# A change to a kernel

A Trainium2 kernel in raw Bass. Each change is traced through the code before it is run; then its result is given, and at the end why.

## The inputs

From the reference program:

~~~python
D_MODEL = 2048
BATCH = 1
SEQ = 256
DEPTH = 2
GRID_W = 64
N_MIXERS = 2
HEAD_DIM = 128
A_HEADS = 16
A_KV_HEADS = 4
ROPE_THETA = 10000.0
A_Q_BLOCK = 128
A_QKV_WIDTH = (A_HEADS + 2 * A_KV_HEADS) * HEAD_DIM
B_GROUPS = ((128, 1), (512, 4), (2048, 16))
B_HEADS_PER_GROUP = 8
B_Q_BLOCK = 64
B_WIDTH = len(B_GROUPS) * B_HEADS_PER_GROUP * HEAD_DIM
B_QKV_WIDTH = 3 * B_WIDTH
REL_BUCKETS = 32
REL_MAX_DISTANCE = 1024
D_FF = 5632
CONV_WIDTH = 3
EPS = 1e-6
NEG_INF = -1e30
N_A_LAYERS = (DEPTH + 1) // 2
N_B_LAYERS = DEPTH // 2
N_MIXERS_2 = 4
GROUP_WIDTH = D_MODEL // N_MIXERS_2
MIX_WIDTH = N_MIXERS_2 * GROUP_WIDTH
N_HEADS = GROUP_WIDTH // HEAD_DIM
Q_BLOCK = 128
RMS_EPS = 1e-6
NEG_INF_2 = -1e30
CMP_LEN = 32
CMP_STRIDE = 16
CMP_HIDDEN = HEAD_DIM
SEL_LEN = 64
SEL_TOPN = 16
WINDOW = 512
FORCED_BONUS = 1e6
MLA_Q_RANK = 384
MLA_KV_RANK = 128
MLA_NOPE = 128
MLA_ROPE = 64
MLA_V = 128
IN_WIDTH = sum(width for _, width in IN_SPLITS)
_drawn_inputs = setup_inputs
def setup_inputs(seed=0):
    out = dict(first_inputs(seed))
    for name, value in second_inputs(seed + 1).items():
        if name != "x":
            out[name + "_2"] = value
    return out
def setup_inputs(seed=0):
    import zlib
    import numpy as np
    out = dict(_drawn_inputs(seed))
    spreads = {}
    factors = {'a_q_gain': 8.0,
     'a_k_gain': 8.0,
     'mix_norm': 6.259,
     'conv_b': 3.063,
     'post_norm_g_2': 2.674,
     'nsa_cmp_pos_k_2': 55.004,
     'nsa_cmp_pos_v_2': 7.559,
     'mla_q_norm_g_2': 8.0,
     'mla_kv_norm_g_2': 8.0}
    for name, (base, spread) in spreads.items():
        noise = np.random.default_rng([zlib.crc32(name.encode()), seed]).standard_normal(out[name].shape)
        drawn = base * np.exp(spread * noise) if base else spread * noise
        out[name] = jnp.asarray(drawn.astype(out[name].dtype))
    for name, factor in factors.items():
        out[name] = (out[name] * factor).astype(out[name].dtype)
    return out
~~~

## The kernel

This version passes the check below. Parts that the changes do not touch are left out, as marked.

~~~python
from contextlib import ExitStack
import concourse.bass as bass
import numpy as np
from concourse import mybir
F32 = mybir.dt.float32
F32R = mybir.dt.float32r
ALU = mybir.AluOpType
ACT = mybir.ActivationFunctionType
AX_X = mybir.AxisListType.X
P = 128
TB = 2
S = TB * P
D = 2048
KT = D // P
FF = 5632
FFC = FF // P
# ... lines 17 to 23 left out
B_HEADS, B_GROUPS = 8, 3
H2 = 4
# ... lines 26 to 32 stand in the diff
        self.units = 4 if kind == "tok" else 2
SB0, NSA0, FOX0, MLA0 = 0, 2048, 3852, 5904
# ... lines 35 to 47 left out
CHUNKS = 34
M0, R0, F0, O0 = 18, 30, 46, 66
OUT_ORDER = (1, 3, 0, 2)
def chunk_columns():
    cols = [None] * CHUNKS
    for it in HYBRID_ITEMS:
# ... lines 54 to 59 stand in the diff
        return m[k0 * P:(k0 + nk) * P, c0:c0 + nc_].rearrange("(k p) n -> p k n", p=P)
    def by_column_group(m, k0, nk, widths):
# ... lines 62 to 66 left out
    def ffn(layer):
        done = 0
        for part in FFN_PARTS:
            for j in range(part // 2):
# ... lines 71 to 80 stand in the diff
    ffn(0)
    for half in range(2):
        for pair in range(2):
# ... lines 84 to 88 left out
        for cg in range(4):
# ... lines 90 to 92 left out
    for layer in range(2):
# ... lines 94 to 97 left out
        for pair in range(2):
# ... lines 99 to 104 left out
def make_core(nc, w, ctx):
    c = Core()
    c.nc, c.w = nc, w
    c.units = weight_units(w)
    c.u0 = 0
    c.stages = 0
    c.sems = ExitStack()
    def sb(name, shape, dt=F32):
        return ctx.enter_context(nc.sbuf_tensor(name, shape, dt))
    c.psum = ctx.enter_context(nc.psum_tensor("bank", [P, 8, 512], F32))
    c.bank = [c.psum[:, i, :] for i in range(8)]
    c.raw, c.low = [], []
# ... lines 117 to 119 left out
    c.high = [sb(f"high{i}", [P, UNIT], F32R) for i in range(SPLIT)]
# ... lines 121 to 123 left out
    c.spare = nc.alloc_sbuf_tensor_at("spare", [P, 2 * KT * S], F32, offset=nc.sbuf_base - 8 * KT * S)
    c.yh = sb("y_high", [P, KT, S], F32R)
    c.yl = sb("y_low", [P, KT, S], F32R)
# ... lines 127 to 133 stand in the diff
    c.small = [sb(f"small{i}", [P, 68]) for i in range(2)]
    c.arrived = [ctx.enter_context(nc.semaphore(f"w_arrived{i}")) for i in range(RAW)]
    c.w_high = ctx.enter_context(nc.semaphore("w_high"))
    c.w_low = ctx.enter_context(nc.semaphore("w_low"))
# ... lines 138 to 142 left out
    c.w_used = ctx.enter_context(nc.semaphore("w_used"))
    c.ssq = sb("sum_squares", [P, 2, TB, 4])
    c.stat = sb("token_stat", [P, 6, TB])
    c.row = sb("token_row", [P, S])
# ... lines 147 to 176 left out
def split_view(c, u):
    k, n = c.units[u].shape[1], c.units[u].shape[2]
    return [t[:, 0:k * n].rearrange("p (k n) -> p k n", k=k) for t in (c.high[u % SPLIT], c.low[u % RAW])]
# ... lines 180 to 182 left out
def three(pe, out, lh, ll, rh, rl, start, stop, skip=False):
    pe.matmul(out, lh, rh, start=start, stop=False, skip_group_check=skip)
    pe.matmul(out, lh, rl, start=False, stop=False, skip_group_check=skip)
    return pe.matmul(out, ll, rh, start=False, stop=stop, skip_group_check=skip)
# ... lines 187 to 193 left out
def stage(c):
# ... lines 195 to 197 left out
    def sb(name, shape, dt=F32):
        return st.enter_context(c.nc.sbuf_tensor(tag + name, shape, dt))
    before, c.sems = c.sems, ExitStack()
# ... lines 201 to 205 left out
    def sem(name):
        sems.append(c.sems.enter_context(c.nc.semaphore(tag + name)))
# ... lines 208 to 219 left out
class Boundary:
    def __init__(self, c, gain_col, late, kind="add"):
        self.c, self.gain_col, self.late, self.kind = c, gain_col, late, kind
        self.n = len(c.boundaries)
        self.taken0, self.squared0, self.inverted0 = (sum(v) for v in zip((0, 0, 0), *[b.totals() for b in c.boundaries]))
        c.boundaries.append(self)
        self.unit = [None] * 4
        self.fg, self.gp, self.o = [None] * 4, [None] * 4, None
# ... lines 228 to 238 left out
    def take(self, dve, g):
        c = self.c
        dve.wait_ge(c.w_used, self.unit[g] + 1)
        for t in range(TB):
            dve.tensor_tensor(self.cols(t, g), self.bank(g, t), self.cols(t, g), ALU.add).then_inc(c.x_taken, 1)
    def take_gained(self, dve, g):
        c = self.c
        dve.wait_ge(c.w_used, self.unit[g] + 1)
        for t in range(TB):
            dve.tensor_tensor(self.o[:, t, g * 512:(g + 1) * 512], self.bank(g, t), self.gp[g], ALU.mult).then_inc(c.x_taken, 1)
    def square_sums(self, act, g):
        c = self.c
        act.wait_ge(c.x_taken, self.taken0 + 2 * (g + 1))
        for t in range(TB):
            act.activation(self.bank(g, t), self.bank(g, t), ACT.Square, accum_out=c.ssq[:, 1, t, g:g + 1]).then_inc(c.o_squared, 1)
    def update(self, dve, g):
        c = self.c
        for t in range(TB):
            dve.scalar_tensor_tensor(out=self.cols(t, g), in0=self.o[:, t, g * 512:(g + 1) * 512], scalar=c.stat[:, 5, t:t + 1],
# ... lines 258 to 279 stand in the diff
            pe.wait_ge(c.x_taken, self.taken0 + 2 * (g + 1))
        if self.kind == "post":
            pe.wait_ge(c.o_squared, 8 * self.posts() + 2 * (g + 1))
        for k in range(4):
            for t in range(TB):
                ins = pe.transpose(self.bank(g, k // 2)[:, k % 2 * S + t * P:k % 2 * S + (t + 1) * P],
                                   c.x[:, t, (4 * g + k) * P:(4 * g + k + 1) * P], c.ident[:, :])
        ins.then_inc(c.x_turned, 1)
    def posts(self):
        return sum(b.kind in ("post", "end") for b in self.c.boundaries[0:self.n])
    def high(self, act, g):
        c = self.c
        act.wait_ge(c.x_turned, 4 * self.n + g + 1)
        for k in range(4):
            kt = 4 * g + k
            ins = act.activation(c.hh[:, kt, :], self.bank(g, k // 2)[:, k % 2 * S:(k % 2 + 1) * S], ACT.Copy,
                                 scale=c.gain[:, self.gain_col + kt:self.gain_col + kt + 1])
            if k % 2:
                ins.then_inc(c.h_high, 1)
    def low(self, dve, g):
        c = self.c
        for k in range(4):
            kt = 4 * g + k
            if k % 2 == 0:
                dve.wait_ge(c.h_high, 8 * self.n + 2 * g + k // 2 + 1)
            ins = dve.scalar_tensor_tensor(out=c.hl[:, kt, :], in0=self.bank(g, k // 2)[:, k % 2 * S:(k % 2 + 1) * S],
                                           scalar=c.gain[:, self.gain_col + kt:self.gain_col + kt + 1],
                                           in1=c.hh[:, kt, :].bitcast(F32), op0=ALU.mult, op1=ALU.subtract)
# ... lines 308 to 314 stand in the diff
                out = c.y[:, (2 * g + t) * 512:(2 * g + t + 1) * 512]
            elif self.kind == "post":
                out = self.o[:, t, g * 512:(g + 1) * 512]
            act.activation(out, self.cols(t, g), ACT.Square, accum_out=c.ssq[:, 0, t, g:g + 1]).then_inc(c.x_squared, 1)
    def await_chunks(self, pe, kt):
        pe.wait_ge(self.c.h_low, 4 * self.n + kt // 4 + 1)
# ... lines 321 to 330 left out
    def stats(self, dve):
        c = self.c
        dve.wait_ge(c.x_squared, self.squared0 + self.totals()[1])
        if self.kind != "final":
            self.invert(dve, self.sums(dve, 0), 1.0 / D, c.stat[:, 1, :]).then_inc(c.r_inverted, 1)
            return
        after, ahead = self.sums(dve, 0), self.sums(dve, 1)
# ... lines 338 to 359 left out
    def take_row(self, act):
        c = self.c
        act.wait_ge(c.row_made, self.rows() + 1)
        act.activation(c.row[:, :], c.bank[0][:, 0:S], ACT.Copy).then_inc(c.row_ready, 1)
    def rows(self):
        return sum(b.kind != "load" for b in self.c.boundaries[0:self.n])
    def await_row(self, eng):
        eng.wait_ge(self.c.row_ready, self.rows() + 1)
    def enter_pe(self, pe, s):
        if self.kind == "post":
            if s == 0:
                self.turn(pe, 0)
                self.turn(pe, 1)
            elif s < 3:
                self.turn(pe, s + 1)
# ... lines 375 to 382 stand in the diff
        if self.kind == "post":
# ... lines 384 to 392 left out
            elif s == 2:
                self.high(act, 3)
                self.square(act, 2)
                self.square(act, 3)
            elif s == 3:
                self.root(act)
# ... lines 399 to 417 stand in the diff
                    act.activation(c.x[:, t, :], c.x[:, t, :], ACT.Copy, scale=c.stat[:, 5, t:t + 1]).then_inc(c.x_whole, 1)
    def enter_dve(self, dve, s):
        if self.kind == "post":
# ... lines 421 to 429 left out
            elif s < 3:
                self.low(dve, s + 1)
            elif s == 3:
# ... lines 433 to 448 stand in the diff
        dve.wait_ge(c.o_squared, 8 * (self.posts() + 1))
        self.invert(dve, self.sums(dve, 1), 1.0 / D, c.stat[:, 2, :]).then_inc(c.o_inverted, 1)
# ... lines 451 to 455 left out
class Tables:
# ... lines 457 to 464 left out
        self.rows = c.spare[0:B_HEADS, 3072:3072 + B_GROUPS * 2 * S].rearrange("h (g n) -> h g n", g=B_GROUPS)
        self.loaded, self.filled, self.turned, self.taken = (
            sem(n) for n in ("tables_loaded", "tables_filled", "tables_turned", "tables_taken"))
    def load(self, sp):
# ... lines 469 to 483 left out
        for layer in range(2):
            for chunk, at in enumerate(chunk_columns()):
                if chunk % 2 == 0:
                    row = layer * CHUNKS + chunk
# ... lines 488 to 495 left out
    def turn(self, pe, k):
        c, bank = self.c, self.c.bank[7]
        if k == 0:
            pe.wait_ge(self.loaded, 16 * self.n_loads)
            for i in range(2):
                pe.transpose(bank[:, i * P:i * P + 68], self.small_rows[:, i, :], c.ident[0:68, 0:68])
            ins = pe.transpose(bank[:, 2 * P:2 * P + 2 * CHUNKS], self.bias_rows[:, :], c.ident[0:2 * CHUNKS, 0:2 * CHUNKS])
        elif k < 3:
            pe.wait_ge(self.taken, 2 + 2 * (k - 1))
            for a in range(4):
                ins = pe.transpose(bank[:, a * 2 * FFC:(a + 1) * 2 * FFC], self.conv_rows[:, k - 1, a, :],
                                   c.ident[0:2 * FFC, 0:2 * FFC])
        else:
            pe.wait_ge(self.filled, 1)
            pe.wait_ge(self.taken, 6 + k - 3)
            g = k - 3
            ins = pe.matmul(bank[0:B_HEADS, :], self.table[:, g * B_HEADS:(g + 1) * B_HEADS], self.hot[:, g, :],
                            start=True, stop=True)
        ins.then_inc(self.turned, 1)
    def fill(self, dve):
        dve.memset(self.table[32:33, :], 1.0).then_inc(self.filled, 1)
    def take(self, dve, k):
        c, bank = self.c, self.c.bank[7]
        dve.wait_ge(self.turned, k + 1)
        if k == 0:
            for i in range(2):
                dve.tensor_copy(c.small[i][:, :], bank[:, i * P:i * P + 68])
            rows = bank[:, 2 * P:2 * P + 2 * CHUNKS].rearrange("p (l k) -> p l k", l=2)
            dve.tensor_scalar(c.bcol[:, :, 0:8], rows[:, :, 0:8], P ** -0.5, None, ALU.mult).then_inc(self.taken, 1)
            dve.tensor_copy(c.bcol[:, :, 8:CHUNKS], rows[:, :, 8:CHUNKS]).then_inc(self.taken, 1)
        elif k < 3:
            dve.tensor_copy(c.conv[k - 1][:, :, :],
                            bank[:, 0:8 * FFC].rearrange("p (a k) -> p a k", a=4)).then_inc(self.taken, 2)
        else:
            dve.tensor_copy(self.rows[:, k - 3, :], bank[0:B_HEADS, :]).then_inc(self.taken, 1)
# ... lines 531 to 538 left out
        ins = pe.transpose(bank[0:wd, at:at + n], piece, c.ident[0:n, 0:n])
# ... lines 540 to 546 left out
    return act.activation(dst, src, ACT.Copy, scale=factor)
class Side:
    def __init__(self, wait=0, lag=2):
        self.wait, self.lag = wait, lag
        self.before, self.scalar, self.vector, self.jobs = None, {}, {}, {}
def qkv_product(c, consts, n_groups, per_group, take, loads, make_side):
    st, sb, sem = stage(c)
    u0 = c.u0
# ... lines 555 to 561 stand in the diff
        own, turned, cleared = (sem(x) for x in ("own", "turned", "cleared"))
        jobs = [(g, job) for g in range(n_groups) for job in side.jobs.get(g, ())]
# ... lines 564 to 570 left out
        def take_group(dve, g):
            dve.wait_ge(c.w_used, u0 + (g + 1) * per_group)
            bound.await_root(dve)
            for t in range(TB):
                take(dve, g, c.bank[4 + 2 * (g % 2) + t], t, bound).then_inc(taken, 1)
        @block.sync
        def _(sp):
            x = c.w["x"][0].rearrange("(t p) d -> p t d", p=P)
            def load_group(g):
                sp.dma_start(c.x[:, :, g * 512:(g + 1) * 512], x[:, :, g * 512:(g + 1) * 512]).then_inc(c.x_loaded[g], 16)
            sp.dma_start(c.ident[:, :], consts["ident"]).then_inc(g_loaded, 16)
# ... lines 582 to 587 stand in the diff
            load_unit(c, sp, 1)
            load_group(2)
# ... lines 590 to 596 left out
        def _(act):
# ... lines 598 to 605 left out
            act.wait_ge(g_taken, 1)
# ... lines 607 to 627 left out
        def _(dve):
            chain = Chain(dve, own)
            def side_work(g, i):
                if g in side.vector and 0 <= i < len(side.vector[g]):
                    if i == 0:
                        dve.wait_ge(taken, 2 * (g + 1))
                    side.vector[g][i](chain)
# ... lines 635 to 642 stand in the diff
            split_low(c, dve, u0 + 1)
            bound.low(dve, 2)
            bound.low(dve, 3)
# ... lines 646 to 658 left out
        def _(pe):
            def transposes(group):
                for i, (g, job) in enumerate(jobs):
                    if g == group:
                        pe.wait_ge(taken, 2 * (g + 1))
                        if left[g]:
                            pe.wait_ge(own, left[g])
# ... lines 666 to 673 stand in the diff
            bound.turn(pe, 3)
            for g in range(n_groups):
                if g >= 2:
                    pe.wait_ge(taken, 2 * (g - 1))
                for q in range(per_group):
                    u = u0 + g * per_group + q
                    transposes(group_before(g * per_group + q))
                    pe.wait_ge(c.w_low, u + 1)
                    if g == 0:
                        bound.await_chunks(pe, 4 * q)
                    wh, wl = split_view(c, u)
# ... lines 685 to 690 left out
                    ins.then_inc(c.w_used, 1)
# ... lines 692 to 694 left out
def out_product(c, per_group, bound=None):
    st, sb, sem = stage(c)
    u0 = c.u0
    n = 4 * per_group
    if bound:
        bound.unit = [u0 + (g + 1) * per_group - 1 for g in range(4)]
    with st:
# ... lines 702 to 719 left out
        def _(dve):
            def take(g):
                dve.wait_ge(c.w_used, u0 + (g + 1) * per_group)
                for t in range(TB):
                    cols = c.x[:, t, g * 512:(g + 1) * 512]
                    dve.tensor_tensor(cols, c.bank[SUM_BANK[g] + t], cols, ALU.add)
# ... lines 726 to 740 left out
        def _(pe):
            for g in range(4):
                for q in range(per_group):
# ... lines 744 to 748 left out
                    wh, wl = split_view(c, u)
# ... lines 750 to 755 left out
                    ins.then_inc(c.w_used, 1)
    c.u0 += n
def ffn(c, layer, enter, leave, scratch=None):
    st, sb, sem = stage(c)
    with st:
# ... lines 761 to 763 left out
        copied, added, summed, centred, conv, silu, gated, rounded, lowered, own, taken = (sem(x) for x in (
# ... lines 765 to 768 left out
        for part in FFN_PARTS:
            parts.append((u, (0 if not parts else parts[-1][1] + parts[-1][2]), part // 2, 4 * len(parts)))
# ... lines 771 to 795 stand in the diff
                par = n0 % 2
                for q in range(4):
                    ch = (q // 2) * FFC + 2 * (s0 + n0) + q % 2
                    act.activation(cv[:, par, q, :], v[:, par, q, :], ACT.Identity, bias=taps[:, 3, ch:ch + 1],
                                   scale=taps[:, 1, ch:ch + 1]).then_inc(centred, 1)
            def after(j, u0, s0, n0):
                if j == 0:
                    act.wait_ge(c.w_used, u0 + 4 * (n0 + 1))
                    act.activation(cv[:, n0 % 2, :, :], c.psum[:, up_banks(n0), S:2 * S], ACT.Copy).then_inc(copied, 1)
                elif j == 1:
                    act.wait_ge(summed, s0 + n0 + 1)
                    centre(n0, s0)
                elif j == 2:
                    act.wait_ge(conv, s0 + n0 + 1)
                    g = cv[:, n0 % 2, 0:2, :]
                    act.activation(g, g, ACT.Silu).then_inc(silu, 1)
# ... lines 812 to 817 stand in the diff
                    split_high(c, act, u0 + j + AHEAD)
                    if not g0:
                        enter.enter_act(act, j)
                for s in range(1, slabs - 1):
                    for j in range(4):
                        split_high(c, act, u0 + 4 * s + j + AHEAD)
                        after(j, u0, s0, s - 1)
                for j in range(4):
                    split_high(c, act, u0 + 4 * (slabs - 1) + j + AHEAD)
# ... lines 827 to 839 stand in the diff
                        skew_row(c, act, scratch, s0 + j // 2)
            if scratch:
                for row in range(sum(p[2] for p in parts), B_GROUPS * B_HEADS):
                    skew_row(c, act, scratch, row)
        @block.vector
        def _(dve):
            def after(j, u0, s0, n0):
                par = n0 % 2
                if j == 0:
                    dve.wait_ge(copied, s0 + n0 + 1)
                    dve.tensor_tensor(v[:, par, :, :], c.psum[:, up_banks(n0), 0:S], cv[:, par, :, :], ALU.add).then_inc(added, 1)
                    enter.await_row(dve)
                    dve.wait_ge(added, s0 + n0 + 1)
                    dve.tensor_tensor(v[:, par, :, :], v[:, par, :, :], c.row[:, :].unsqueeze(1).broadcast_to([P, 4, S]),
                                      ALU.mult).then_inc(summed, 1)
                elif j == 1:
                    dve.wait_ge(centred, 4 * (s0 + n0 + 1))
                    for tap, src, dst in ((0, slice(0, S - 1), slice(1, S)), (2, slice(1, S), slice(0, S - 1))):
                        for q in range(4):
                            ch = (q // 2) * FFC + 2 * (s0 + n0) + q % 2
                            out = cv[:, par, q, dst]
                            if tap:
                                dve.wait_ge(own, 4 * (s0 + n0) + q + 1)
# ... lines 863 to 867 left out
                elif j == 2:
                    dve.wait_ge(silu, s0 + n0 + 1)
                    dve.tensor_tensor(sg[:, par, :, :], cv[:, par, 0:2, :], cv[:, par, 2:4, :], ALU.mult).then_inc(gated, 1)
                elif j == 3:
                    dve.wait_ge(rounded, s0 + n0 + 1)
                    at = slice(2 * n0, 2 * n0 + 2)
                    dve.tensor_tensor(c.yl[:, at, :], sg[:, par, :, :], c.yh[:, at, :].bitcast(F32),
                                      ALU.subtract).then_inc(lowered, 1)
            def take(u0, slabs, g):
                dve.wait_ge(c.w_used, u0 + 4 * slabs + final_unit(slabs, g) + 1)
# ... lines 878 to 883 stand in the diff
                for j in range(4):
                    if not g0:
                        enter.enter_dve(dve, j)
# ... lines 887 to 896 left out
                for j in range(2 * slabs):
# ... lines 898 to 900 left out
                    if g0 < 8:
# ... lines 902 to 917 stand in the diff
            def slab(u0, s0, n0, g0):
                if s0 + n0 == 1:
                    enter.await_row(pe)
                if s0 + n0 >= 2:
                    pe.wait_ge(added, s0 + n0 - 1)
                if g0 and n0 < 2:
                    pe.wait_ge(taken, 2 * (g0 - 2 + 2 * n0))
                for q in range(4):
                    u = u0 + 4 * n0 + q
                    if s0 + n0 == 0:
                        enter.enter_pe(pe, q)
                        enter.await_chunks(pe, q // 2 * 8 + 7)
                    pe.wait_ge(c.w_low, u + 1)
                    wh, wl = split_view(c, u)
                    for m in range(2):
                        bank = c.psum[:, up_banks(n0).start + q % 2 * 2 + m, :]
                        for k in range(8):
                            kt = (q // 2) * 8 + k
                            pe.matmul(bank[:, :], wh[:, k, m * P:(m + 1) * P], c.h[:, kt, :, :].rearrange("p a n -> p (a n)"),
                                      start=kt == 0, stop=False, skip_group_check=True)
                            ins = pe.matmul(bank[:, 0:S], wl[:, k, m * P:(m + 1) * P], c.hh[:, kt, :],
# ... lines 939 to 964 stand in the diff
                down(u0, s0, slabs, g0)
    c.u0 = u
def turn_stage(c, jobs):
    st, sb, sem = stage(c)
# ... lines 969 to 984 left out
def attention(c, units, joint=False, make_tables=None):
    st, sb, sem = stage(c)
# ... lines 987 to 990 left out
    with st:
# ... lines 992 to 998 left out
        scored, masked, exped, weighted, turned, copied, valued, gated, rounded, lowered, joined, own = (sem(x) for x in (
# ... lines 1000 to 1119 left out
            def low(n):
                for s in range(nout):
                    dve.wait_ge(rounded, n * nout + s + 1)
                    kt = units[n]["out"][s]
                    dve.tensor_tensor(c.yl[:, kt, :], out[:, s, :], c.yh[:, kt, :].bitcast(F32),
                                      ALU.subtract).then_inc(lowered, 1)
# ... lines 1126 to 1162 left out
            def high(n):
                for s in range(nout):
                    act.wait_ge(gated, n * nout + s + 1)
                    act.activation(c.yh[:, units[n]["out"][s], :], out[:, s, :], ACT.Copy).then_inc(rounded, 1)
# ... lines 1167 to 1183 left out
        def take(dve, g, bank, t, bound):
            return dve.tensor_scalar(qkv[:, t, g * 512:(g + 1) * 512], bank[:, :], bound.per_token(dve, t), None, ALU.mult)
# ... lines 1186 to 1190 left out
            part = sb("part", [P, 4, P])
            square = sb("square", [P, P])
# ... lines 1193 to 1263 left out
def b_project(c, scratch, q_t, k_t, v, bias, first_head, enter):
    st, sb, sem = stage(c)
    u0 = c.u0
    slabs = 3 * B_GROUPS
    with st:
# ... lines 1269 to 1291 left out
            def take(m):
                dve.wait_ge(c.w_used, u0 + 2 * (m + 1))
                if enter and m == 0:
                    enter.await_row(dve)
                g, kind = m // 3, m % 3
                bank = c.bank[4 + m % 4]
                if kind < 2:
                    dve.scalar_tensor_tensor(out=(q_t, k_t)[kind][:, g, :, :], in0=bank.rearrange("p (h q) -> p h q", h=2),
                                             scalar=P ** -0.5 if kind == 0 else 1.0,
                                             in1=c.row[:, :].unsqueeze(1).broadcast_to([P, 2, S]),
                                             op0=ALU.mult, op1=ALU.mult).then_inc(taken, 1)
                else:
                    for t in range(TB):
                        ins = dve.tensor_scalar(v[:, t, g, :], bank[:, t * S:(t + 1) * S], c.stat[:, 4, t:t + 1], None, ALU.mult)
                    ins.then_inc(taken, 1)
# ... lines 1307 to 1315 left out
        def _(pe):
            for m in range(slabs):
                if m >= 4:
                    pe.wait_ge(taken, m - 3)
                for q in range(2):
# ... lines 1321 to 1326 left out
                    wh, wl = split_view(c, u)
# ... lines 1328 to 1338 left out
def mixer_b(c, consts, scratch, enter, leave):
    outer = ExitStack()
    with outer:
        def sb(name, shape):
            return outer.enter_context(c.nc.sbuf_tensor(name, shape, F32))
# ... lines 1344 to 1357 left out
def broadcast_row(sp, dst, row, sem):
    sp.dma_start(dst, row.unsqueeze(0).broadcast_to([P, row.shape[0]])).then_inc(sem, 16)
class Head:
    def __init__(self, kind, head, first, last, score, value, mask, score_at, turn_at, weight=None):
        self.kind, self.head, self.first, self.last = kind, head, first, last
# ... lines 1363 to 1371 left out
class Hybrid:
# ... lines 1373 to 1383 left out
        self.row = [sb(f"row{i}", [P, 524]) for i in range(2)]
# ... lines 1385 to 1406 left out
        self.first = []
# ... lines 1408 to 1456 left out
    def inputs_of(self, it):
        part, late = it.head // H2, it.head % H2 // 2
# ... lines 1459 to 1475 left out
    def run(self, layer, enter, leave):
        c = self.c
        self.layer, self.enter, self.leave = layer, enter, leave
        self.u0, self.small = c.u0, c.small[layer]
        leave.unit = [self.u0 + O0 + j for j in (6, 7, 14, 15)]
# ... lines 1481 to 1487 stand in the diff
                sem(x) for x in ("parked", "restored", "tables_in", "w1_in0", "w1_in1", "mla_in", "row_in0"))
            (self.row_in1, self.gains_in, self.final_in, self.halved, self.added, self.ranked, self.placed) = (
                sem(x) for x in ("row_in1", "gains_in", "final_in", "halved", "added", "ranked", "placed"))
# ... lines 1491 to 1494 left out
            (self.valued, self.gated, self.rounded, self.lowered, self.blocks, self.hidden, self.product) = (
                sem(x) for x in ("valued", "gated", "rounded", "lowered", "blocks", "hidden", "product"))
# ... lines 1497 to 1513 left out
        return self.first.index(s) if s in self.first else None
# ... lines 1515 to 1519 left out
    def sync(self, sp):
        c, w, layer = self.c, self.c.w, self.layer
        parked = self.parked_x.rearrange("(t p) d -> p t d", p=P)
        small = [(self.tab[:, :, :, :], self.consts["rope"]), (self.cmask[:, :, :, :], self.consts["cmask"]),
# ... lines 1524 to 1526 left out
                 (self.fb[:, :], w["fox_forget_bias_2"][layer].unsqueeze(0).broadcast_to([P, H2])),
                 (self.w2[:, 0, :], w["nsa_cmp_w2_k_2"][layer]), (self.w2[:, 1, :], w["nsa_cmp_w2_v_2"][layer])]
# ... lines 1529 to 1542 stand in the diff
                    sp.wait_ge(c.x_updated, 8)
                sp.dma_start(parked, c.x[:, :, :]).then_inc(self.parked, 16)
# ... lines 1545 to 1547 left out
                sp.dma_start(self.w1[i], src).then_inc((self.w1_in0, self.w1_in1)[i], 16)
            for r, n in enumerate(self.toks):
# ... lines 1550 to 1555 stand in the diff
            load_unit(c, sp, self.u0 + s + RAW)
            if s == 18:
# ... lines 1558 to 1566 left out
                sp.dma_start(self.w_ukv, w["mla_w_ukv_2"][layer]).then_inc(self.mla_in, 16)
# ... lines 1568 to 1586 left out
    def pe_project(self, pe, s):
# ... lines 1588 to 1596 left out
        wh, wl = split_view(c, u)
# ... lines 1598 to 1612 left out
    def pe_out(self, pe, j):
        c = self.c
        pair, q, g = j // 8, j % 8 // 2, j % 2
# ... lines 1616 to 1626 left out
        wh, wl = split_view(c, u)
# ... lines 1628 to 1699 left out
        c, bank = self.c, self.c.bank[3]
# ... lines 1701 to 1794 left out
        bank = 4 + 2 * (n % 2)
# ... lines 1796 to 1800 left out
    def act_place(self, act, n):
# ... lines 1802 to 1805 left out
        for k in range(2):
            act.activation(dst[:, k, :], self.tmp[:, n % 2, k, :], ACT.Identity if self.gate_part(n) is None else ACT.Silu,
                           bias=self.c.bcol[:, self.layer, it.chunk + k:it.chunk + k + 1],
                           scale=self.scale_of(it)).then_inc(self.placed, 1)
    def scale_of(self, it):
        return P ** -0.5 if it.chunk < 8 else 1.0
    def act_jobs(self, act, s):
        c, bank = self.c, self.c.bank[3]
        def take(n, dst, src, scale):
            act.wait_ge(self.jobs, n + 1)
            act.activation(dst, src, ACT.Copy, scale=scale).then_inc(self.jobs_taken, 1)
# ... lines 1817 to 1825 left out
        if s in (M0 + 10, M0 + 11):
            k = 2 * (s - M0 - 10)
            act.wait_ge(self.jobs, s - M0 - 3)
            for i in range(2):
                ins = act.activation(self.lat_t[:, k + i, :], pairs[:, i, :], ACT.Copy,
                                     scale=self.small[:, 64 + k + i:65 + k + i])
# ... lines 1832 to 1916 left out
        return buffer[:, h:h + 2, :]
# ... lines 1918 to 1928 stand in the diff
            n = self.item_before(s)
# ... lines 1930 to 1939 left out
    def dve_evict(self, dve, s, n):
        c, it = self.c, HYBRID_ITEMS[n]
        bank = 4 + 2 * (n % 2)
        if it.kind == "tok":
            r, dst = self.toks.index(n), self.destination(n)
            dve.wait_ge((self.row_in0, self.row_in1)[r % 2], 16 * (r // 2 + 1))
            dve.wait_ge(c.w_used, self.u0 + s)
            if r == 0:
                self.enter.await_root(dve)
# ... lines 1949 to 2037 left out
    def dve_other(self, dve, chain, s):
        c, bank = self.c, self.c.bank[3]
# ... lines 2040 to 2090 left out
        if s in (M0 + 14, M0 + 17):
            pair = (s - M0 - 14) // 3
            dve.wait_ge(self.jobs, s - M0 - 3)
            qr, part = self.qr_t[:, pair, :], self.scratch[:, 0:S]
# ... lines 2095 to 2109 left out
def scoped(c, outer, tag):
    def sb(name, shape, dt=F32):
        return outer.enter_context(c.nc.sbuf_tensor(f"{tag}_{name}", shape, dt))
    return sb
def rotate(chain, x3, tab, t, heads, width, part, done=None):
# ... lines 2115 to 2117 left out
        ins = dve.tensor_tensor(part[:, 0:heads, o:o + hw], x3[:, :, q:q + hw],
                                tab[:, 1, t, o:o + hw].unsqueeze(1).broadcast_to([P, heads, hw]), ALU.mult)
    chain.link(ins)
    chain.link(dve.tensor_tensor(x3, x3, tab[:, 0, t, 0:width].unsqueeze(1).broadcast_to([P, heads, width]), ALU.mult))
    ins = dve.tensor_tensor(x3, x3, part[:, 0:heads, 0:width], ALU.add)
# ... lines 2123 to 2127 left out
    st, sb, sem = stage(c)
# ... lines 2129 to 2157 left out
def end_stage(c, bound, out):
    st, sb, sem = stage(c)
    with st:
        stored = sem("stored")
        block = st.enter_context(c.nc.Block())
        rows = out[0].rearrange("(t p) d -> p t d", p=P)
        @block.sync
        def _(sp):
            for g in range(4):
                sp.wait_ge(c.x_updated, 8 * bound.posts() + 2 * (g + 1))
                sp.dma_start(rows[:, :, g * 512:(g + 1) * 512], c.x[:, :, g * 512:(g + 1) * 512]).then_inc(stored, 16)
# ... lines 2169 to 2179 left out
def build(nc, w, consts, scratch, out):
    with ExitStack() as ctx:
# ... lines 2182 to 2186 left out
        def leave_b():
# ... lines 2188 to 2197 stand in the diff
            to_second = Boundary(c, GAIN_PRE + KT, [], "post")
            hybrid.run(0, to_first, to_second)
# ... lines 2200 to 2203 left out
def constants():
# ... lines 2205 to 2220 left out
    rows, cols = tables(t // 64, 32), tables(t % 64, 32)
# ... lines 2222 to 2245 left out
def kernel(**inputs):
# ... lines 2247 to 2256 left out
    scratch = [nc.dram_tensor(name, shape, F32, kind="Internal").ap() for name, shape in (
# ... lines 2258 to 2262 left out
~~~

## The check

Each version is built for the chip and then run in the instruction-level simulator with its race detector on. The run must end, and the outputs must be finite and agree with the reference within bounds. A version can fail by a data race, a semaphore race, a deadlock, NaN or inf, wrong values, a read of memory that it has not written, or a refusal by the build. The simulator fills memory that was never written with NaN and refuses most reads of bytes that still belong to an earlier tile.

## Change 1, to the kernel above

~~~diff
--- before.py
+++ after.py
@@ -26,7 +26,7 @@
 N_CMP = (S - 32) // 16 + 1
 SKEW = P * (2 * S + 1)
 FFN_PARTS = (16, 16, 12)
-GAIN_MIX, GAIN_FFN, GAIN_PRE = 0, 2 * KT, 4 * KT
+GAIN_MIX, GAIN_FFN, GAIN_PRE, GAIN_END = 0, 2 * KT, 4 * KT, 6 * KT
 class Item:
     def __init__(self, kind, c0, width, chunk=None):
         self.kind, self.c0, self.width, self.chunk = kind, c0, width, chunk
@@ -54,6 +54,9 @@
         if it.kind == "chan":
             cols[it.chunk], cols[it.chunk + 1] = it.c0, it.c0 + P
     return cols
+def down_order(part, last):
+    order = [(2 * pair + cg, k) for pair in range(2) for k in range(0, part, 4) for cg in range(2)]
+    return order[0:part // 2] + sorted(order[part // 2:]) if last else order
 def weight_units(w):
     units = []
     def rows(m, k0, nk, c0, nc_):
@@ -71,10 +74,8 @@
                 for k in (0, 8):
                     for half in range(2):
                         units.append(rows(w["w_up"][layer], k, 8, half * FF + (done + 2 * j) * P, 256))
-            for pair in range(2):
-                for k in range(0, part, 4):
-                    for cg in range(2):
-                        units.append(rows(w["w_down"][layer], done + k, 4, (2 * pair + cg) * 512, 512))
+            for cg, k in down_order(part, done + part == FFC):
+                units.append(rows(w["w_down"][layer], done + k, 4, cg * 512, 512))
             done += part
     by_column_group(w["a_w_qkv"][0], 0, KT, (512,) * 6)
     by_column_group(w["a_w_o"][0], 0, KT, (512,) * 4)
@@ -127,7 +128,7 @@
     c.y = nc.alloc_sbuf_tensor_at("y", [P, 2 * KT * S], F32, offset=nc.sbuf_base - 8 * KT * S)
     c.ident = sb("ident", [P, P])
     c.bcol = sb("bias_columns", [P, 2, CHUNKS])
-    c.gain = sb("gain", [P, 6 * KT])
+    c.gain = sb("gain", [P, 7 * KT])
     c.eps = sb("eps", [P, 1])
     c.conv_all = sb("conv", [P, 2 * 4 * 2 * FFC])
     c.conv = [c.conv_all[:, i * 8 * FFC:(i + 1) * 8 * FFC].rearrange("p (a k) -> p a k", a=4) for i in range(2)]
@@ -258,22 +259,21 @@
                                      in1=self.cols(t, g), op0=ALU.mult, op1=ALU.add).then_inc(c.x_updated, 1)
     def square_early(self, act, g):
         c = self.c
-        act.wait_ge(c.x_taken, self.taken0 + 2 * (g + 1))
+        act.wait_ge(c.h_low, 4 * self.n + g + 1)
         for t in range(TB):
             act.activation(self.bank(g, t), self.cols(t, g), ACT.Square, accum_out=c.ssq[:, 1, t, g:g + 1]).then_inc(c.x_squared, 1)
     def scale(self, dve, g):
         c = self.c
+        dve.wait_ge(c.x_turned, 4 * self.n + g + 1)
         dve.wait_ge(c.x_squared, self.squared0 + self.squares_early(g))
         for t in range(TB):
             dve.tensor_tensor(self.cols(t, g), self.cols(t, g), self.fg[g], ALU.mult).then_inc(c.x_scaled, 1)
     def squares_early(self, g):
-        return 2 * (g + 1) if g not in self.late else 4 * self.late[0] + 2 * (g - self.late[0] + 1)
+        return (2, 4, 8, 14)[g]
     def turn(self, pe, g):
         c = self.c
         if self.kind == "load":
             pe.wait_ge(c.x_loaded[g], 16)
-        elif self.kind == "final":
-            pe.wait_ge(c.x_scaled, 2 * (g + 1))
         elif self.kind == "post":
             pe.wait_ge(c.x_updated, 8 * self.posts() + 2 * (g + 1))
         else:
@@ -308,7 +308,10 @@
         ins.then_inc(c.h_low, 1)
     def square(self, act, g):
         c = self.c
-        act.wait_ge(c.h_low, 4 * self.n + g + 1)
+        if self.kind == "final":
+            act.wait_ge(c.x_scaled, 2 * (g + 1))
+        else:
+            act.wait_ge(c.h_low, 4 * self.n + g + 1)
         for t in range(TB):
             out = self.bank(g, t)
             if self.kind == "load":
@@ -375,8 +378,7 @@
             elif s == 4:
                 self.make_row(pe)
         elif s == 1:
-            for g in self.late:
-                self.turn(pe, g)
+            self.turn(pe, 3)
         elif s == 3:
             self.make_row(pe)
     def enter_act(self, act, s):
@@ -399,19 +401,22 @@
             elif s == 4:
                 self.take_row(act)
             return
-        if s == 0 and self.kind == "final":
-            for g in self.late:
-                self.square_early(act, g)
+        final = self.kind == "final"
+        if s == 0 and final:
+            self.square(act, 2)
         if s == 1:
-            for g in self.late:
-                self.high(act, g)
-            for g in self.late:
-                self.square(act, g)
+            self.high(act, 3)
+            if final:
+                self.square_early(act, 3)
+            else:
+                self.square(act, 3)
         if s == 2:
+            if final:
+                self.square(act, 3)
             self.root(act)
         if s == 3:
             self.take_row(act)
-            if self.kind == "final":
+            if final:
                 c = self.c
                 act.wait_ge(c.x_squared, self.squared0 + 16)
                 for t in range(TB):
@@ -433,16 +438,12 @@
                 self.stats(dve)
             return
         if s == 0:
-            for g in self.late:
-                if g != self.late[0] or len(self.late) == 1 or self.kind == "final":
-                    self.take(dve, g)
+            self.take(dve, 3)
+        if s == 1:
+            self.low(dve, 3)
+        if s == 2:
             if self.kind == "final":
-                for g in self.late:
-                    self.scale(dve, g)
-        if s == 1:
-            for g in self.late:
-                self.low(dve, g)
-        if s == 2:
+                self.scale(dve, 3)
             self.stats(dve)
     def invert_sums(self, dve):
         c = self.c
@@ -555,7 +556,7 @@
     n = n_groups * per_group
     bound = Boundary(c, GAIN_MIX, (), "load")
     with st:
-        gain_rows = sb("gain_rows", [6 * KT, P])
+        gain_rows = sb("gain_rows", [7 * KT, P])
         g_loaded, g_turned, g_taken = (sem(x) for x in ("gains_loaded", "gains_turned", "gains_taken"))
         taken = sem("taken")
         side = make_side(sb, sem, taken, bound)
@@ -582,6 +583,8 @@
             for name, at in (("mix_norm", GAIN_MIX), ("ffn_norm", GAIN_FFN), ("pre_norm_g_2", GAIN_PRE)):
                 sp.dma_start(gain_rows[at:at + 2 * KT, :],
                              c.w[name].rearrange("l (k p) -> (l k) p", p=P)).then_inc(g_loaded, 16)
+            sp.dma_start(gain_rows[GAIN_END:GAIN_END + KT, :],
+                         c.w["final_norm"].rearrange("(k p) -> k p", p=P)).then_inc(g_loaded, 16)
             load_group(0)
             load_unit(c, sp, 0)
             load_group(1)
@@ -635,8 +638,10 @@
                 left[g] = chain.n
             dve.memset(c.eps[:, :], EPS)
             dve.wait_ge(g_turned, 1)
-            dve.tensor_copy(c.gain[:, :], c.bank[2][:, 0:6 * KT]).then_inc(g_taken, 1)
+            dve.tensor_copy(c.gain[:, :], c.bank[2][:, 0:7 * KT]).then_inc(g_taken, 1)
             dve.wait_ge(g_taken, 1)
+            first = c.gain[:, GAIN_PRE:GAIN_PRE + KT]
+            dve.tensor_tensor(first, first, c.gain[:, GAIN_END:GAIN_END + KT], ALU.mult)
             bound.low(dve, 0)
             split_low(c, dve, u0)
             bound.low(dve, 1)
@@ -666,8 +671,8 @@
                         if i >= 4:
                             pe.wait_ge(cleared, i - 3)
                         transpose_job(c, pe, job, c.bank[i % 4]).then_inc(turned, 1)
-            pe.wait_ge(g_loaded, 64)
-            pe.transpose(c.bank[2][:, 0:6 * KT], gain_rows[:, :], c.ident[0:6 * KT, 0:6 * KT]).then_inc(g_turned, 1)
+            pe.wait_ge(g_loaded, 80)
+            pe.transpose(c.bank[2][:, 0:7 * KT], gain_rows[:, :], c.ident[0:7 * KT, 0:7 * KT]).then_inc(g_turned, 1)
             for g in range(3):
                 bound.turn(pe, g)
             pe.wait_ge(g_taken, 1)
@@ -771,25 +776,27 @@
             u += 2 * part + part
         end = u
         taps = c.conv[layer]
-        def final_unit(slabs, g):
+        def final_unit(slabs, g, last=False):
+            if last and g >= 2:
+                return slabs + slabs // 2 * (g - 1) - 1
             return (g // 2) * slabs + slabs - 2 + g % 2
         def up_banks(n0):
             return slice(0, 4) if n0 % 2 else slice(4, 8)
         def down_bank(g, t):
             return c.bank[SUM_BANK[g] + t]
         u0, _, slabs, _ = parts[-1]
-        leave.unit = [u0 + 4 * slabs + final_unit(slabs, g) for g in range(4)]
-        fg = sb("final_gain", [P, D // 2]) if leave.kind == "final" else None
+        leave.unit = [u0 + 4 * slabs + final_unit(slabs, g, True) for g in range(4)]
+        fg = sb("final_gain", [P, 3 * 512]) if leave.kind == "final" else None
         fg_loaded = sem("final_gain_loaded") if leave.kind == "final" else None
         if fg is not None:
-            leave.fg[0], leave.fg[1] = fg[:, 0:512], fg[:, 512:1024]
+            leave.fg[0:3] = [fg[:, g * 512:(g + 1) * 512] for g in range(3)]
         @block.sync
         def _(sp):
             for u0, s0, slabs, _ in parts:
                 for j in range(6 * slabs):
                     load_unit(c, sp, u0 + j + RAW)
                 if fg is not None and u0 == parts[0][0]:
-                    broadcast_row(sp, fg[:, :], c.w["final_norm"][0:D // 2], fg_loaded)
+                    broadcast_row(sp, fg[:, :], c.w["final_norm"][0:3 * 512], fg_loaded)
         @block.scalar
         def _(act):
             def centre(n0, s0):
@@ -812,6 +819,16 @@
                 elif j == 3:
                     act.wait_ge(gated, s0 + n0 + 1)
                     act.activation(c.yh[:, 2 * n0:2 * n0 + 2, :], sg[:, n0 % 2, :, :], ACT.Copy).then_inc(rounded, 1)
+            def leave_scalar(act, j):
+                final = leave.kind == "final"
+                if j in (1, 2, 4):
+                    leave.high(act, j - 1 - j // 4)
+                if final and j in (2, 3, 5):
+                    leave.square_early(act, j - 2 - j // 5)
+                if final and j in (4, 5):
+                    leave.square(act, j - 4)
+                if not final and j in (3, 4, 5):
+                    leave.square(act, j - 3)
             split_high(c, act, parts[0][0] + 1)
             for u0, s0, slabs, g0 in parts:
                 for j in range(4):
@@ -827,13 +844,8 @@
                     after(j, u0, s0, slabs - 2)
                 for j in range(2 * slabs):
                     after(j, u0, s0, slabs - 1)
-                    if g0 == 8 and slabs <= j < slabs + 2:
-                        if leave.kind == "final":
-                            leave.square_early(act, j - slabs)
-                    if g0 == 8 and slabs + 1 <= j < slabs + 3:
-                        leave.high(act, j - slabs - 1)
-                    if g0 == 8 and slabs + 3 <= j < slabs + 5:
-                        leave.square(act, j - slabs - 3)
+                    if g0 == 8:
+                        leave_scalar(act, j - slabs)
                     if u0 + 4 * slabs + j + AHEAD <= end:
                         split_high(c, act, u0 + 4 * slabs + j + AHEAD)
                     if scratch and s0 + j // 2 < B_GROUPS * B_HEADS and j % 2 == 0:
@@ -878,6 +890,15 @@
                 for t in range(TB):
                     cols = c.x[:, t, g * 512:(g + 1) * 512]
                     dve.tensor_tensor(cols, down_bank(g, t)[:, :], cols, ALU.add).then_inc(taken, 1)
+            def leave_vector(dve, j):
+                if j in (-1, 0, 3):
+                    leave.take(dve, j + 1 - j // 3)
+                if j in (1, 2, 4):
+                    leave.low(dve, j - 1 - j // 4)
+                if leave.kind == "final" and j >= 3:
+                    if j == 3:
+                        dve.wait_ge(fg_loaded, 16)
+                    leave.scale(dve, j - 3)
             last = None
             split_low(c, dve, parts[0][0] + 1)
             for u0, s0, slabs, g0 in parts:
@@ -902,16 +923,8 @@
                         for g in range(2):
                             if j == final_unit(slabs, g):
                                 take(u0, slabs, g)
-                    elif slabs - 1 <= j < slabs + 1:
-                        leave.take(dve, j - slabs + 1)
-                    elif slabs + 1 <= j < slabs + 3:
-                        leave.low(dve, j - slabs - 1)
-                    if g0 == 8 and leave.kind == "final" and slabs <= j < slabs + 2:
-                        if j == slabs:
-                            dve.wait_ge(fg_loaded, 16)
-                        leave.scale(dve, j - slabs)
-                    if g0 == 8 and leave.kind == "add" and j == 2 * slabs - 1:
-                        leave.take(dve, 2)
+                    else:
+                        leave_vector(dve, j - slabs)
                 last = (u0, slabs)
         @block.tensor
         def _(pe):
@@ -939,26 +952,22 @@
                                             start=False, stop=kt == 15, skip_group_check=True)
                     ins.then_inc(c.w_used, 1)
             def down(u0, s0, slabs, g0):
-                per = slabs // 2
-                for pair in range(2):
-                    pe.wait_ge(added, s0 + slabs - 1 + pair)
-                    for q in range(per):
-                        for g in (2 * pair, 2 * pair + 1):
-                            j = pair * 2 * per + 2 * q + g % 2
-                            if g0 == 8 and slabs + 1 <= j < slabs + 3:
-                                leave.turn(pe, j - slabs - 1)
-                            u = u0 + 4 * slabs + pair * 2 * per + 2 * q + g % 2
-                            pe.wait_ge(c.w_low, u + 1)
-                            if g == 0:
-                                pe.wait_ge(lowered, s0 + 2 * (q + 1))
-                            wh, wl = split_view(c, u)
-                            for t in range(TB):
-                                out = down_bank(g, t)[:, :]
-                                for k in range(4):
-                                    ins = three(pe, out, c.yh[:, 4 * q + k, t * P:(t + 1) * P],
-                                                c.yl[:, 4 * q + k, t * P:(t + 1) * P], wh[:, k, :], wl[:, k, :],
-                                                q == 0 and k == 0, q == per - 1 and k == 3)
-                            ins.then_inc(c.w_used, 1)
+                for j, (g, k0) in enumerate(down_order(2 * slabs, g0 == 8)):
+                    if j % slabs == 0:
+                        pe.wait_ge(added, s0 + slabs - 1 + j // slabs)
+                    if g0 == 8 and j - slabs in (1, 2, 4):
+                        leave.turn(pe, j - slabs - 1 - (j - slabs) // 4)
+                    u = u0 + 4 * slabs + j
+                    pe.wait_ge(c.w_low, u + 1)
+                    if g == 0:
+                        pe.wait_ge(lowered, s0 + k0 // 2 + 2)
+                    wh, wl = split_view(c, u)
+                    for t in range(TB):
+                        for k in range(4):
+                            ins = three(pe, down_bank(g, t)[:, :], c.yh[:, k0 + k, t * P:(t + 1) * P],
+                                        c.yl[:, k0 + k, t * P:(t + 1) * P], wh[:, k, :], wl[:, k, :],
+                                        k0 + k == 0, k0 + k == 2 * slabs - 1)
+                    ins.then_inc(c.w_used, 1)
             for u0, s0, slabs, g0 in parts:
                 for s in range(slabs):
                     slab(u0, s0, s, g0)
@@ -1481,7 +1490,7 @@
         leave.gp, leave.o = self.gains(), self.o
         enter.o = self.o
         if enter.kind == "final":
-            enter.fg[2], enter.fg[3] = self.row[0][:, 0:512], self.row[1][:, 0:512]
+            enter.fg[3] = self.row[1][:, 0:512]
         st, _, sem = stage(c)
         with st:
             (self.parked, self.restored, self.tables_in, self.w1_in0, self.w1_in1, self.mla_in, self.row_in0) = (
@@ -1529,14 +1538,11 @@
         self.n_tables = len(small)
         for s in range(O0 + KT):
             if s == 0 and self.enter.kind == "final":
-                for g in (2, 3):
-                    broadcast_row(sp, self.enter.fg[g], w["final_norm"][g * 512:(g + 1) * 512], self.final_in)
+                broadcast_row(sp, self.enter.fg[3], w["final_norm"][3 * 512:4 * 512], self.final_in)
             if s == 1:
                 for dst, src in small:
                     sp.dma_start(dst, src).then_inc(self.tables_in, 16)
-                if self.enter.kind == "final":
-                    sp.wait_ge(c.x_scaled, 8)
-            if s == 2:
+            if s == (3 if self.enter.kind == "final" else 2):
                 if self.enter.kind == "final":
                     sp.wait_ge(c.x_whole, 2)
                 else:
@@ -1550,6 +1556,8 @@
                 if s == max(1, self.first[n] - 2):
                     if r >= 2:
                         sp.wait_ge(self.taken, 2 * (self.toks[r - 2] + 1))
+                    if r == 1 and self.enter.kind == "final":
+                        sp.wait_ge(c.x_scaled, 8)
                     it = HYBRID_ITEMS[n]
                     broadcast_row(sp, self.row[r % 2][:, 0:it.width], w["b_in_2"][layer, it.c0:it.c0 + it.width],
                                   (self.row_in0, self.row_in1)[r % 2])
@@ -1918,11 +1926,11 @@
     def vector(self, dve):
         c = self.c
         chain = Chain(dve, self.own)
-        if self.enter.kind == "final":
-            dve.wait_ge(self.final_in, 32)
         self.enter.enter_dve(dve, 0)
         split_low(c, dve, self.u0 + 1)
         for s in range(O0 + KT):
+            if s == 2 and self.enter.kind == "final":
+                dve.wait_ge(self.final_in, 16)
             if s:
                 self.enter.enter_dve(dve, s)
             self.dve_weights(dve, chain, s)
@@ -2188,10 +2196,10 @@
             after_b.append(Boundary(c, GAIN_FFN + KT, [3]))
             return after_b[0]
         mixer_a(c, consts, scratch, leave_a)
-        to_b = Boundary(c, GAIN_MIX + KT, [2, 3])
+        to_b = Boundary(c, GAIN_MIX + KT, [3])
         ffn(c, 0, after_a[0], to_b, scratch)
         mixer_b(c, consts, scratch, to_b, leave_b)
-        to_first = Boundary(c, GAIN_PRE, [2, 3], "final")
+        to_first = Boundary(c, GAIN_PRE, [3], "final")
         ffn(c, 1, after_b[0], to_first)
         with ExitStack() as outer:
             hybrid = Hybrid(c, consts, scratch[2], scoped(c, outer, "hy"))
~~~

### Trace

1. The hunks in order:
- `GAIN_END` = 96 is added.
- `down_order` is added, and `weight_units` uses it.
- `c.gain` grows from 96 to 112 columns.
- `square_early`, `scale`, `squares_early`, `turn` and `square` change their waits on `h_low`, `x_turned`, `x_squared` and `x_scaled`.
- `enter_pe`, `enter_act` and `enter_dve` treat group 3 as the only late group, so groups 0..2 move into the FFN, but for the "final" kind's `square(act, 2)`, which `enter_act` runs at s = 0.
- `gain_rows` becomes [112, 128], with one more load, `g_loaded` to 80, and an in-place product on gain columns 64:80.
- `final_unit`, `fg` (3*512), `leave_scalar`, `leave_vector` and `down` are rewritten.
- In the hybrid, `fg[2]` is dropped, and the `final_in` wait, parking and the `x_scaled` wait are moved.
- `to_b` and `to_first` get late list [3].

2. Gain loading. Does 80 match the increments? The identity load gives 16, the three named norms give 48 and `final_norm` gives 16, which totals 80. The rows are 0:32, 32:64, 64:96 and 96:112, so all 112 are written. The transpose writes `c.bank[2][:, 0:112]`, 448 bytes and inside one bank, with `ident[0:112, 0:112]`. The counts close.

3. The in-place product reads gain 64:80 and 96:112 after `dve.wait_ge(g_taken, 1)`. The ACT work that `g_taken` releases here uses `GAIN_MIX` columns from 0, which are disjoint. Layer 1 of pre-norm at 80:96 is untouched. Both operands are F32 in SBUF. Since `turn` no longer waits for the scaled x, the extra factor belongs in this gain, and the algebra holds.

4. Weight order for the last part: `part` = 12 and `slabs` = 6. `order[0:6]` is (0,0),(1,0),(0,4),(1,4),(0,8),(1,8). The sorted tail is (2,0),(2,4),(2,8),(3,0),(3,4),(3,8). `weight_units` selects this with `done + part == FFC`: 32+12 = 44. `down` selects it with `g0 == 8`, where `g0` is 0, 4, 8. Both sides agree.

5. `final_unit(6, g, True)` gives 4 and 5 for g = 0, 1. For g = 2 it gives 6+3*1-1 = 8, and for g = 3 it gives 6+3*2-1 = 11. These are the last units of each group in step 4, so `leave.unit` is right.

6. `down` waits. `j % slabs == 0` at j = 0 and 6 waits for `added` at s0+5 and s0+6, as the removed pair loop did. For g = 0, k0 = 0, 4, 8 gives `lowered` s0+2, s0+4, s0+6, equal to the old `2 * (q + 1)`. Start is at k0+k = 0 and stop at 11. For a 16-part, the order is the old nest. The product itself is unchanged.

7. PE turns, with j' = j-6: `j - slabs - 1 - (j - slabs) // 4` gives group 0 at j'=1, group 1 at j'=2 and group 2 at j'=4 (4-1-1). ACT `high` and DVE `low` use the same formula and positions.

8. DVE takes: `if j in (-1, 0, 3): leave.take(dve, j + 1 - j // 3)`. Are these groups 0, 1, 2?
- j' = -1: Python's `-1 // 3` is -1, so the argument is -1+1+1 = 1.
- j' = 0: the argument is 1.
- j' = 3: the argument is 3+1-1 = 3.

The groups taken are 1, 1, 3. Groups 0 and 2 are never taken here. `enter_dve` at s = 0 takes only 3, so nothing later supplies them.

9. Effect on the semaphore. Each `take` adds 2 to `x_taken`. The first take(1), at DVE trip 5, waits for `w_used` past unit 5. The second, at trip 6, waits for the same value. `x_taken` is then `taken0` + 4. PE `turn(0)` at j = 7 needs `taken0` + 2 and `turn(1)` at j = 8 needs `taken0` + 4, so both pass. Group 0 is transposed without its FFN sum, and group 1 holds its last sum twice.

10. Trip j = 9 on DVE: take(3) executes `dve.wait_ge(c.w_used, self.unit[3] + 1)`, where unit[3] is down unit 11. PE can run unit 9 but at j = 10 calls `leave.turn(pe, 2)` before that unit's matmuls. With kind "add" this is `pe.wait_ge(c.x_taken, self.taken0 + 2 * (g + 1))`, which is `taken0` + 6. Only take(3) can raise `x_taken` from +4 to +6, and take(3) needs unit 11, which PE issues after unit 10. Could another increment help? Of the printed lines, only `take` and `take_gained` raise `x_taken`, and both sit later on the same blocked DVE stream. PE and DVE therefore wait on each other. Weight split-ahead cannot break the cycle, since the turn precedes units 10 and 11 on PE.

11. This occurs already in `ffn(c, 0, ..., to_b, ...)`, where `to_b` has kind "add". The final-kind code is never reached.

12. Earlier suspicion: the second take(1) reads `cols(t, 1)` that the first wrote, and `take` has no wait on `x_taken`. The Trainium skill's Vector engine page says that the drain between operations does not make a same-engine read-after-write safe, though one intervening operation removed the stale read. Here take t = 1 lies between. Any waits in the second vector loop's body at lines 898-900 and in `split_low` are left out. An ordering report is possible at trip 6, but the printed lines do not settle it.

13. Remaining places. `leave_scalar` for "final" calls `square_early` for groups 0, 1, 2 at j' = 2, 3, 5, and `square` for 0 and 1 at 4 and 5. With two `square_early(3)` increments at the next stage, the thresholds 2, 4, 8, 14 fit the order e0, e1, s0, e2, s1, s2, e3. In the hybrid, one `final_in` load gives 16, matching `wait_ge(self.final_in, 16)`. `row[1]` is reloaded only after `x_scaled` 8, so that reuse is closed.

14. Ranking. The cyclic wait between PE `turn(2)` and DVE `take(3)` is certain on every schedule. Wrong sums for groups 0 and 1 exist too but never reach an output. The repeated in-place add could be reported as a race slightly earlier, but that rests on unseen lines. The forecast is a hang in the first FFN's last down product.

Verdict before the run: it deadlocks (chance of passing: 2 in 100).

### Result

The version failed with a data race.

~~~text
RaceCondition: Single-core race (core 0)
READ(x) without proper synchronization with prior op WRITE(x) which is DVE instruction #717, but this READ is only synchronized with DVE instructions through #714.
Prior Instruction I-4420 : DVE TensorTensor wait:S[w_used]>=166 out=[dt.float32@x_set+512:[[4096, 128], [1, 512]]] in=[dt.float32@bank_set+3072:[[4096, 128], [1, 512]], dt.float32@x_set+512:[[4096, 128], [1, 512]]] op=AluOpType.add  update:S[x_taken]++1
Current Instruction I-4425 : DVE TensorTensor wait:S[w_used]>=166 out=[dt.float32@x_set+512:[[4096, 128], [1, 512]]] in=[dt.float32@bank_set+3072:[[4096, 128], [1, 512]], dt.float32@x_set+512:[[4096, 128], [1, 512]]] op=AluOpType.add  update:S[x_taken]++1
~~~

## Trying a fix

Step 8 found the fault. I-4420 and I-4425 are its repeated `take(1)`: both add bank_set+3072 into x_set+512 after w_used 166, and the second read is synchronized only through #714, not write #717. The repair must map positions -1, 0, 3 to groups 0, 1, 2.

~~~diff
--- before.py
+++ after.py
@@ -893,5 +893,5 @@
             def leave_vector(dve, j):
                 if j in (-1, 0, 3):
-                    leave.take(dve, j + 1 - j // 3)
+                    leave.take(dve, (-1, 0, 3).index(j))
                 if j in (1, 2, 4):
                     leave.low(dve, j - 1 - j // 4)
~~~

Groups 0, 1 and 2 are now taken once each, after down units 4, 5 and 8, so no sum is added twice and `x_taken` reaches +6 before `turn(2)` at unit 10, without unit 11. The formulas for `turn`, `high`, `low` and `square_early` already give 0, 1, 2. The main risk is the final-kind path, which the first fault hid: its `x_squared` thresholds close, but waits in left-out hybrid lines could still collide. Chance of passing: 84 in 100.

The patched version passed the check.

The run confirms that the patched version builds, ends without a race or a hang and gives values within bounds, the final-kind path included; it was not run on a chip. The patch cures the fault: each early group is added once, in its own columns. It adds no wait and gives up no part of the change. The other hunks passed together; no run tested one of them alone.

## Why change 1 failed

A wait orders an instruction after an earlier one only if its count cannot be met before the earlier one is done. Both calls wait on `w_used` for one count, which PE reaches without either add, and `take` waits on nothing that the first add raises. The Trainium skill's Vector engine page agrees that a same-engine read-after-write needs a semaphore. The removed `j - slabs + 1` gave distinct groups, whose columns are disjoint, so no order was needed.

A chip would be harmed too, by the index (not run): PE's `turn(2)` and DVE's `take(3)` wait on each other. The race alone might do no damage, because the t = 1 add lies between, and one intervening DVE operation removed the staleness in the page's measurement.

The trace in hindsight. Step 8 found the cause and step 9 the doubled add. Step 9's "without its FFN sum" says too much: group 0 lacks only the last part's sum, since `take(u0, slabs, g)` added those of the first two parts. Step 12 even named the pair, then left it open with "the printed lines do not settle it". It allowed for a wait in left-out lines and noted the intervening operation, which the page reports as a measurement and the checker did not accept.

The printed lines pointed to the race. The two calls have the same threshold, which PE reaches without waiting for the first add. PE's first printed wait on the new `x_taken` values is `turn(0)`, one trip after the second take.

Step 14 then ranked the hang first because it is certain. The race comes at trip 6, while PE blocks at j = 10, so it is met earlier. The cycle in step 10 holds by the printed waits, but the failing run stopped before it. The patched version does not have it: its third call is take(2), which lifts `x_taken` to `taken0` + 6 and needs only unit 8.

To carry over. Evaluate a schedule formula at every trip that uses it: here the floor division gave a wrong group at the negative position -1 and at the positive position 3. If the formula repeats an in-place VectorE update, check that an explicit drain stands between the two or that some wait before the second update can only be met after the first is done; a wait of both on one semaphore for the same count does not order them.
